# A change to a kernel

A Trainium2 kernel in raw Bass. Each change is traced through the code before it is run; then its result is given, and at the end why.

## The inputs

From the reference program:

~~~python
D_MODEL = 1024
BATCH = 1
SEQ = 256
DEPTH = 2
ATTN_HEADS = 4
HEAD_DIM = 64
ATTN_W = ATTN_HEADS * 2 * HEAD_DIM
ROT_DIM = HEAD_DIM // 4
ROPE_THETA = 500000.0
Q_BLOCK = 128
CONV_W = 512
CONV_K = 31
D_FF = ((int(math.ceil(8 * D_MODEL / 3)) + 255) // 256) * 256
N_BRANCH = 2
Q_OFF = 0
K_OFF = Q_OFF + ATTN_W
V_OFF = K_OFF + ATTN_W
C_OFF = V_OFF + ATTN_W
G_OFF = C_OFF + 2 * CONV_W
N_IN = G_OFF + N_BRANCH * D_MODEL
N_MOD = 6
DEPTH_2 = 1
POOL_WIDTH = D_MODEL // 2
POOL_WINDOWS = (2, 4, 8, 16)
POOL_GROUPS = len(POOL_WINDOWS)
POOL_GC = POOL_WIDTH // POOL_GROUPS
ATTN_HEADS_2 = (D_MODEL // 2) // HEAD_DIM
ATTN_WIDTH = ATTN_HEADS_2 * HEAD_DIM
MOBA_BLOCK = 256
MOBA_TOPK = 3
QUERY_CHUNK = 64
ROT_DIM_2 = HEAD_DIM // 4
IN_WIDTH = 2 * POOL_WIDTH + 4 * ATTN_WIDTH + N_BRANCH * D_MODEL
EPS = 1e-6
CHUNK = 64
D_MIX = D_MODEL
CONV_GROUPS = 8
CONV_GROUP_DIM = 64
W_CONV = CONV_GROUPS * CONV_GROUP_DIM
CONV_K_3 = 3
LRU_HEADS = 8
LRU_HEAD_DIM = 64
LRU_CONV_K = 4
def setup_inputs(seed=0):
    out = dict(first_inputs(seed))
    for name, value in second_inputs(seed + 1).items():
        if name != "x":
            out[name + "_2"] = value
    for name, value in third_inputs(seed + 2).items():
        if name != "x":
            out[name + "_3"] = value
    return out
def setup_inputs(seed=0):
    import zlib
    import numpy as np
    out = dict(_drawn_inputs(seed))
    spreads = {}
    factors = {'conv_ln_g': 3.943,
     'b_ada_2': 3.833,
     'norm_final_3': 8.089,
     'lru_ba_3': 18.063,
     'lru_bx_3': 3.463,
     'lambda_q2': 2.707,
     'subln_g': 5.196,
     'conv_ln_b': 6.854,
     'norm2_g': 2.85,
     'g_norm_2': 3.162,
     'pool_scale_2': 2.843}
    for name, (base, spread) in spreads.items():
        noise = np.random.default_rng([zlib.crc32(name.encode()), seed]).standard_normal(out[name].shape)
        drawn = base * np.exp(spread * noise) if base else spread * noise
        out[name] = __import__('jax').numpy.asarray(drawn.astype(out[name].dtype))
    for name, factor in factors.items():
        out[name] = (out[name] * factor).astype(out[name].dtype)
    return out
~~~

## The kernel

This version passes the check below. Parts that the changes do not touch are left out, as marked.

~~~python
import math
from contextlib import ExitStack
import concourse.bass as bass
from concourse import mybir
ALU = mybir.AluOpType
ACT = mybir.ActivationFunctionType
AX = mybir.AxisListType
F32 = mybir.dt.float32
F32R = mybir.dt.float32r
I32 = mybir.dt.int32
P = 128
D = 1024
KD = D // P
S = 256
T = S // P
W = 512
KW = W // P
NT = 512
RAW = 6
SPL = 3
AHEAD = 2
FB = 256
# ... lines 23 to 26 left out
E = 8
# ... lines 28 to 35 left out
COL = {}
for _name, _rows in PARAM_ROWS:
    COL[_name] = sum(COL_ROWS for _, COL_ROWS in PARAM_ROWS[:len(COL)])
# ... lines 39 to 41 left out
    ident = np.eye(P, dtype=np.float32)
# ... lines 43 to 48 left out
    before = (np.arange(P)[:, None] < np.arange(P)[None, :]).astype(np.float32)
    iota = np.broadcast_to(np.arange(P, dtype=np.float32), (P, P))
# ... lines 51 to 59 left out
    square = np.stack([ident, rot, tri, before, iota, misc], 1).reshape(P, 6 * P)
# ... lines 61 to 70 left out
        self.count = {"act": 0, "dve": 0}
# ... lines 72 to 78 left out
        for src in sources:
# ... lines 80 to 101 left out
def build(nc, a, out):
# ... lines 103 to 111 left out
        for t, half in (HALVES_FIRST if n == 0 else TILES_FIRST) if splits else ():
            plan.split(f"norm{n}.{t}{half}")
    def plan_linear(name, w, cols, evac, n0=0, rows=KD, unsplit=False):
# ... lines 115 to 141 left out
        def gu(s, k):
            return [(slice(0, 1024), tiles(gate)[:, k:k + 4, s * FB:(s + 1) * FB]),
                    (slice(1024, 2048), tiles(up)[:, k:k + 4, s * FB:(s + 1) * FB])]
        def dn(s):
            return halves(tiles(down)[:, 2 * s:2 * s + 2, :], D)
# ... lines 147 to 153 left out
        for i, src in enumerate(ffn_sources(gate, up, down, steps)):
# ... lines 155 to 170 left out
        for ch, src in enumerate(column_chunks(w, 2048)):
# ... lines 172 to 254 left out
    MOE0 = len(plan.chunks)
# ... lines 256 to 264 left out
    def freed_by_rests(n):
        return n + 1 - sum(1 for m in UNSPLIT if PLACE[m] <= n)
    STEPS3 = F3 // FB
    PER = 3 * STEPS3
    assert PER % RAW == 0 and PER % SPL == 0
    ctx = ExitStack()
    with ctx:
        def sb(name, shape, dt=F32):
            return ctx.enter_context(nc.sbuf_tensor(name, shape, dt))
        sems = {}
        def sem(name):
            if name not in sems:
                sems[name] = ctx.enter_context(nc.semaphore(name))
            return sems[name]
        raw = sb("raw", [P, RAW, 2048])
# ... lines 280 to 282 left out
        xn = sb("xn", [P, T, D])
        hT = sb("hT", [P, KD, S])
        hTh = sb("hTh", [P, KD, S], F32R)
        hTl = sb("hTl", [P, KD, S], F32R)
        cst = sb("cst", [P, 6, P])
        ident, rot, tri, before, iota = (cst[:, i, :] for i in range(5))
        freq = cst[:, 5, 0:2]
        ones = sb("ones", [P, P])
        prm = sb("prm", [P, PARAM_TILES * P])
        trig = sb("trig", [P, 2, S])
        gbc = sb("gbc", [P, 2, D])
# ... lines 294 to 300 stand in the diff
        sm = sb("sm", [P, 288])
        pair = [ctx.enter_context(nc.psum_tensor(f"pair{i}", [P, 2, 512], F32)) for i in range(3)]
        tb = [ctx.enter_context(nc.psum_tensor(f"tb{i}", [P, 512], F32)) for i in range(2)]
# ... lines 304 to 306 left out
        conv = aw[:, 2048:3072].rearrange("p (g s) -> p g s", s=S)
# ... lines 308 to 311 left out
        ss, rstd = sm[:, 0:2], sm[:, 2:4]
# ... lines 313 to 327 left out
        pos = sm[:, 128:144].rearrange("p (t e) -> p t e", t=T)
        comb = sm[:, 144:160].rearrange("p (t e) -> p t e", t=T)
        sel = sm[:, 160:176].rearrange("p (t e) -> p t e", t=T)
# ... lines 331 to 343 left out
            def did(self, ins):
                self.n += 1
                ins.then_inc(self.sem, 1)
            def now(self):
                self.eng.wait_ge(self.sem, self.n)
        class At:
            def __init__(self, k, turn=0, per=0):
                self.k, self.turn, self.per = k, turn, per
                self.place = PLACE[k] if k < MOE0 else k + NMOD
                self.raw, self.split = self.place % RAW, k % SPL
            def next(self, d=1):
                return At(self.k + d, self.turn, self.per)
            def heads(self):
                return self.turn * self.per + split_chunks(self.k)
            def count(self, d=0):
                return self.turn * self.per + (self.k + 1 + d)
            def placed(self, d=0):
                return self.turn * self.per + freed_by_rests(self.place + d)
            def landed(self):
                return self.turn * (32 * self.per // RAW) + 32 * (self.place // RAW + 1)
# ... lines 364 to 366 left out
        landed = [sem(f"chunk_landed{i}") for i in range(RAW)]
        heads_done, rests_done, chunk_used = sem("heads_done"), sem("rests_done"), sem("chunk_used")
        job_done, evac = sem("job_done"), {"act": sem("evac_act"), "dve": sem("evac_dve")}
# ... lines 370 to 374 left out
        def col8(name, l):
            return pcol(name, 8 * l, 8)
        def jobs_done(name):
            n = plan.jobs[name][0]
            return sum(1 for m in plan.order[:n + 1] if not plan.jobs[m][2])
# ... lines 380 to 388 left out
        EXPERT_BANKS = pair
        def over(ap, shape, axis):
            return ap.unsqueeze(axis).to_broadcast(shape)
        DENSE = [(0, F1 // FB), (1, F1 // FB), (2, F3 // FB)]
        STEP0 = {0: 0, 1: F1 // FB, 2: 2 * (F1 // FB), 3: 2 * (F1 // FB) + F3 // FB}
# ... lines 394 to 408 left out
        G = gat[:, :, :].rearrange("p t n -> p (t n)")
        upu = G[:, 0:KW * (3 + S)].rearrange("p (g s) -> p g s", s=3 + S)
        lru_a = G[:, 1036:2060].rearrange("p (g s) -> p g s", s=S)
        lru_t = G[:, 2060:3084].rearrange("p (g s) -> p g s", s=S)
        aw4 = [aw[:, i * 1024:(i + 1) * 1024].rearrange("p (g s) -> p g s", s=S) for i in range(3)]
        kq = [qkv[:, i, :].rearrange("p (g s) -> p g s", s=S) for i in range(3)]
        praw = aw[:, 1024:1024 + PARAM_TILES * P].rearrange("p (c n) -> p c n", n=P)
# ... lines 416 to 426 stand in the diff
        FFN_SUMS = {(0, 2): ((0, 5, 0), (0, 5, 1)), (0, 4): ((1, 3),), (0, 5): ((1, 4),), (0, 7): ((1, 2, 0), (1, 2, 1)),
                    (0, 9): ((1, 0),), (0, 10): ((1, 1),),
                    (1, 4): ((1, 5, 0), (1, 5, 1)), (1, 5): ((2, 0),), (1, 7): ((2, 1),), (1, 8): ((2, 2, 0), (2, 2, 1))}
        def accumulator(n):
            k, j = SLICES[n]
            if (k, j) == (0, 3):
                return xn[:, 1, :]
# ... lines 434 to 446 left out
        def _(sp):
            sp.dma_start(praw, a["params"].rearrange("(c p) n -> p c n", p=P)).then_inc(sem("params_landed"), 16)
            sp.dma_start(cst[:, :, :], a["square"].rearrange("p (c n) -> p c n", n=P)).then_inc(sem("const_landed"), 16)
            def load(place, waited, landed_sem, parts, freed=rests_done):
                wait(sp, freed, waited)
                for part, src in parts:
                    dst = raw[:, place % RAW, part]
                    if len(src.shape) == 3:
                        dst = dst.rearrange("p (k n) -> p k n", n=src.shape[2])
                    sp.dma_start(dst, src).then_inc(landed_sem, 16)
            for n, (_, _, parts) in enumerate(plan.seq):
                if n == 2:
                    sp.dma_start(x[:, :, :], a["x"][0].rearrange("(t p) n -> p t n", p=P)).then_inc(sem("x_landed"), 16)
                there = [k for k in UNSPLIT if PLACE[k] == n - RAW]
                if there:
                    load(n, there[0] + 1, landed[n % RAW], parts, freed=chunk_used)
                else:
                    load(n, freed_by_rests(n - RAW), landed[n % RAW], parts)
            eg = a["moe_w_gate_3"][0].rearrange("e (c p) n -> p (e c) n", p=P)
# ... lines 466 to 500 stand in the diff
            pool.memset(ones[:, :], 1.0).then_inc(sem("ones_ready"), 1)
            own.did(pool.memset(upad[:, :, :], 0.0))
            own.now()
            pool.sem_inc(sem("pads_zero"), 1)
            for i, name in enumerate(("lambda_q1", "lambda_k1", "lambda_q2", "lambda_k2")):
                pool.dma_start(lamrow[:, i, :, 0:64], a[name].unsqueeze(0)).then_inc(sem("lambdas_landed"), 16)
            pool.dma_start(posi, a["positions"][0:1, :].to_broadcast([P, S])).then_inc(sem("positions_landed"), 16)
            def gate_bias(k, j):
                src = a["ada_b"][k:k + 1, :] if k < 2 else a["b_ada_2"][0:1, :]
                pool.dma_start(gbc[:, j // 3, :], src[:, j * D:(j + 1) * D].to_broadcast([P, D])).then_inc(sem(f"gate_bias{k}_{j}"), 16)
# ... lines 511 to 519 left out
            pool.dma_start(angle, a["rows"][4:5, :].to_broadcast([P, S])).then_inc(sem("angle_landed"), 16)
            pool.wait_ge(sem("block_done"), 1)
            pool.wait_ge(htl_ready, plan.splits["norm4.11"])
            pool.dma_start(invcnt, a["rows"][0:4, :].unsqueeze(0).to_broadcast([P, 4, S])).then_inc(sem("pool_landed"), 16)
            pool.dma_start(wgrp, a["w_pool_grp_2"][0].rearrange("g c d -> c g d")).then_inc(sem("pool_landed"), 16)
            pool.wait_ge(job_done, jobs_done("pool"))
            pool.dma_start(gbc[:, 1, :], a["g_final_2"].unsqueeze(0).to_broadcast([P, D])).then_inc(sem("final_g_landed"), 16)
            pool.wait_ge(sem("block_done"), 2)
            pool.dma_start(gbc[:, 1, :], a["norm_final_3"].unsqueeze(0).to_broadcast([P, D])).then_inc(sem("final_g_landed"), 16)
            pool.dma_start(wrt, a["w_router_3"][0].rearrange("(k p) e -> p k e", p=P)).then_inc(sem("router_landed"), 16)
            own.did(pool.memset(gbc[:, 0, :], 0.0))
            own.now()
            for l in range(2):
                if l == 1:
                    pool.wait_ge(job_done, jobs_done("lrui0"))
                for i, name in enumerate(("lru_wa_3", "lru_wx_3")):
# ... lines 536 to 541 stand in the diff
        @block.scalar
        def _(act):
            own = Ops(act, "act_own")
            fed = [0]
            tally = {"squared": 0, "half": 0, "mean": 0, "scaled": 0}
            def make_head(c):
                act.wait_ge(landed[c.raw], c.landed())
                wait(act, chunk_used, c.count(-SPL))
                act.activation(head[:, c.split, :], raw[:, c.raw, :], ACT.Copy).then_inc(heads_done, 1)
# ... lines 551 to 565 left out
            def square(src, col):
                width, n = src.shape[-1], tally["squared"]
                wait(act, sem("squared"), n - (1 if width == NT else 0))
                out_ = junk[:, n % 2 * NT:n % 2 * NT + NT] if width == NT else junk
                act.activation(out_, src, ACT.Square, scale=D ** -0.5, accum_out=col).then_inc(sem("squared"), 1)
                tally["squared"] += 1
            def half_squares(t, j, twice):
                cols = slice(j * NT, (j + 1) * NT)
# ... lines 574 to 731 left out
            def silu_gate(c, s, nt, b, banks):
                act.wait_ge(chunk_used, c.count())
                src = banks[0][:, 0:T, 0:FB] if nt == T else banks[0][:, b:b + 1, 0:FB]
                act.activation(sg[:, 0:nt, :], src, ACT.Silu).then_inc(sem("silu_ready"), 1)
            def turned_head(s, nt):
                act.wait_ge(turned, s + 1)
                act.activation(aTh[:, :, 0:nt * P], tb[0][:, :].rearrange("p (k s) -> p k s", k=2)[:, :, 0:nt * P],
                               ACT.Copy).then_inc(ath_ready, 1)
            def ffn_step(c, s, nt, b, banks):
                make_head(c.next(2))
                turned_head(s, nt)
                make_head(c.next(3))
                silu_gate(c.next(1), s + 1, nt, b, banks)
                make_head(c.next(4))
# ... lines 746 to 827 left out
            for l in range(2):
# ... lines 829 to 845 left out
                act.activation(lru_t, lru_t, ACT.Sqrt, scale=-1.0).then_inc(sem("b_root"), 1)
# ... lines 847 to 854 left out
                    ffn(*DENSE[2])
                    norm_of_ffn(7, *DENSE[2])
# ... lines 857 to 897 stand in the diff
        def _(dve):
            own = Ops(dve, "dve_own")
            did, now = own.did, own.now
            fed = [0]
            tally = {"squared": 0, "half": 0, "root": 0, "tile0": 0, "y": 0, "mean": 1}
            seen = [0]
            last_mod = [0]
            def make_rest(c):
                dve.wait_ge(heads_done, c.heads())
                dve.tensor_tensor(rest[:, c.split, :], raw[:, c.raw, :], head[:, c.split, :].bitcast(F32),
                                  ALU.subtract).then_inc(rests_done, 1)
# ... lines 909 to 1012 left out
            def rest_turned(n, t, half):
                toks, ks = slice(t * P, (t + 1) * P), slice(4 * half, 4 * half + 4)
# ... lines 1015 to 1018 left out
            def add_half(y, t, j, gate, g):
                cols = slice(j * NT, (j + 1) * NT)
# ... lines 1021 to 1035 left out
            def norm_of_product(n, name, gate, scale, shift, g=None, taken=((), ())):
# ... lines 1037 to 1043 left out
                dve.wait_ge(sem("half_changed"), tally["half"])
                dve.sem_inc(evac["dve"], 1)
# ... lines 1046 to 1051 left out
                for part in taken[1]:
                    mod_take(*part)
# ... lines 1054 to 1060 stand in the diff
                    rest_turned(n, 0, 0)
                dve.wait_ge(chunk_used, last_chunk(f"{name}.1") + 1)
                add_half(ps[:, 1:2, :], 1, 1, gate, g)
                dve.wait_ge(sem("half_changed"), tally["half"])
                dve.sem_inc(evac["dve"], 1)
                if n != 8:
                    rest_turned(n, 0, 1)
                else:
# ... lines 1069 to 1075 stand in the diff
                evac_turned(n, 1, 1, scale, shift)
                if n != 8:
                    rest_turned(n, 1, 0)
                    rest_turned(n, 1, 1)
                else:
                    dve.wait_ge(sem("hT_ready"), len(plan.splits) + 4)
                    dve.sem_inc(evac["dve"], 1)
# ... lines 1083 to 1297 left out
            def gated_hidden(s, nt, b, banks):
                dve.wait_ge(sem("silu_ready"), s + 1)
                up = banks[0][:, 0:T, FB:2 * FB] if nt == T else banks[0][:, b:b + 1, FB:2 * FB]
                dve.tensor_tensor(act_[:, 0:nt, :], sg[:, 0:nt, :], up, ALU.mult).then_inc(act_ready, 1)
            def turned_rest(s, nt):
                dve.wait_ge(ath_ready, s + 1)
                dve.tensor_tensor(aTl[:, :, 0:nt * P], tb[0][:, :].rearrange("p (k s) -> p k s", k=2)[:, :, 0:nt * P],
                                  aTh[:, :, 0:nt * P].bitcast(F32), ALU.subtract).then_inc(atl_ready, 1)
            def ffn_step(c, s, nt, b, banks):
                make_rest(c.next(2))
                turned_rest(s, nt)
                make_rest(c.next(3))
                gated_hidden(s + 1, nt, b, banks)
                make_rest(c.next(4))
# ... lines 1312 to 1547 left out
            dve.sem_inc(sem("chosen"), 1)
            did(dve.tensor_tensor(m2, m2, m1, ALU.subtract))
            now()
            dve.sem_inc(sem("gap_ready"), 1)
            dve.wait_ge(sem("ranks_done"), 1)
            did(dve.tensor_copy(pos.rearrange("p t e -> p (t e)"), tb[1][:, 32:48]))
# ... lines 1554 to 1601 stand in the diff
            did(dve.reciprocal(m1, m1))
            now()
            did(dve.tensor_tensor(m2, m2, m1, ALU.mult))
            now()
            for t in range(T):
                did(dve.tensor_scalar(comb[:, t, :], first8[:, t, :], m1[:, t:t + 1], None, ALU.mult))
            now()
            for t in range(T):
# ... lines 1610 to 1616 stand in the diff
            now()
            did(dve.tensor_reduce(rstd[:, 0:1], w8[:, 0, :], AX.X, ALU.max))
            now()
# ... lines 1620 to 1639 stand in the diff
            dve.tensor_scalar(ss, ss, 1.0 / D, 1e-6, ALU.mult, ALU.add).then_inc(sem("last_mean_square"), 1)
            dve.wait_ge(sem("last_root"), 1)
            did(dve.reciprocal(rstd, rstd))
            now()
            dve.wait_ge(sem("final_g_landed"), 48)
            for t in range(T):
                ins = dve.scalar_tensor_tensor(out=xn[:, t, :], in0=x[:, t, :], scalar=rstd[:, t:t + 1], in1=gbc[:, 1, :],
# ... lines 1647 to 1649 left out
        def _(pe):
# ... lines 1651 to 1658 left out
            def linear(name, cols, turn=False, splits=(), k0=0, attn=None):
                for j in range(cols // NT):
# ... lines 1661 to 1664 left out
                    for ch in range(nch):
# ... lines 1666 to 1672 left out
                        for k in range(4):
# ... lines 1674 to 1676 left out
                            first, last = ch == 0 and k == 0, ch == nch - 1 and k == 3
# ... lines 1678 to 1682 left out
                            else:
                                wcols = slice(k * NT, (k + 1) * NT)
                                for t in range(T):
                                    toks = slice(t * P, (t + 1) * P)
# ... lines 1687 to 1833 left out
            def turn_hidden(s, nt):
                pe.wait_ge(act_ready, s + 1)
                wait(pe, atl_ready, s)
                for t in range(nt):
                    for k in range(2):
                        ins = pe.transpose(tb[0][:, k * S + t * P:k * S + (t + 1) * P], act_[:, t, k * P:(k + 1) * P], ident)
                ins.then_inc(turned, 1)
            def down(c, s, tiles_, first, last, banks, used=True):
                pe.wait_ge(rests_done, c.placed())
                pe.wait_ge(atl_ready, s + 1)
                for k in range(2):
                    for t in tiles_:
                        toks = slice(t * P, (t + 1) * P)
                        for n in range(2):
                            wcols = slice(k * D + n * NT, k * D + (n + 1) * NT)
                            ins = three(banks[1 + t][:, n, :], aTh[:, k, toks], aTl[:, k, toks], head[:, c.split, wcols],
                                        rest[:, c.split, wcols], first and k == 0, last and k == 1)
                if used:
                    ins.then_inc(chunk_used, 1)
# ... lines 1853 to 1863 left out
            def ffn_step(c, s, tiles_, first, b, lag, banks, sums=()):
                gate_up(c, s + 1, 0, tiles_, b, s + 1 - lag, banks)
                turn_hidden(s, len(tiles_))
                for part in sums[0:1]:
                    mod_sum(*part)
                gate_up(c.next(1), s + 1, 1, tiles_, b, None, banks)
                for part in sums[1:2]:
                    mod_sum(*part)
                down(c.next(2), s, tiles_, first, False, banks)
# ... lines 1873 to 1991 left out
            for half in range(2):
                pe.wait_ge(sem("hT_ready"), len(plan.splits) + 3 + half)
                logits(1, range(4 * half, 4 * half + 4))
            pe.wait_ge(sem("chosen"), 1)
            both = sel.rearrange("p t e -> p (t e)")
            pe.matmul(tb[1][:, 32:48], before, both, start=True, stop=True)
            pe.matmul(tb[1][:, 48:64], ones[:, :], both, start=True, stop=True).then_inc(sem("ranks_done"), 1)
            pe.wait_ge(sem("xn_ready"), 2)
            def gather(count):
                pe.wait_ge(sem("picks_ready"), count)
                for k in range(KD):
                    for t in range(T):
                        ins = pe.matmul(pair[2][:, k // 4, (k % 4) * P:(k % 4 + 1) * P], xn[:, t, k * P:(k + 1) * P], ptok[:, t, :],
# ... lines 2005 to 2010 stand in the diff
                for n in range(2):
                    for k in range(2):
                        wcols = slice(k * D + n * NT, k * D + (n + 1) * NT)
# ... lines 2014 to 2058 stand in the diff
          "lru_wa_3", "lru_wx_3", "w_out_3", "ffn_w_gate_3", "ffn_w_up_3", "ffn_w_down_3", "w_router_3",
          "moe_w_gate_3", "moe_w_up_3", "moe_w_down_3"]
def kernel(**inputs):
# ... lines 2062 to 2065 left out
    square, rows = shape_constants()
# ... lines 2067 to 2078 left out
~~~

## The check

Each version is built for the chip and then run in the instruction-level simulator with its race detector on. The run must end, and the outputs must be finite and agree with the reference within bounds. A version can fail by a data race, a semaphore race, a deadlock, NaN or inf, wrong values, a read of memory that it has not written, or a refusal by the build. The simulator fills memory that was never written with NaN and refuses most reads of bytes that still belong to an earlier tile.

## Change 1, to the kernel above

~~~diff
--- before.py
+++ after.py
@@ -294,7 +294,9 @@
         aTh = sb("aTh", [P, 2, S], F32R)
         aTl = sb("aTl", [P, 2, S], F32R)
         qkv = sb("qkv", [P, 3, 1024])
+        gat_at = nc.sbuf_base
         gat = sb("gat", [P, T, 2048])
+        y_parts = nc.alloc_sbuf_tensor_at("y_parts", [P, 2, D], F32R, offset=gat_at)
         upad = sb("upad", [P, KW, 30 + S])
         aw = sb("aw", [P, 3072])
         oT = sb("oT", [P, KW, S])
@@ -416,11 +418,9 @@
         lamrow = xn[0:1, 0, 0:512].rearrange("p (a l n) -> p a l n", a=4, l=2)
         angle = aw[:, S:2 * S]
         ptok = aw[:, 0:256].rearrange("p (t n) -> p t n", t=T)
-        token_weight = aw[:, 256:256 + T]
-        slot_weight = aw[:, 260:261]
         pslot = aTh[:, :, P:S]
-        y_hi, y_lo = hTh[:, :, P:S], hTl[:, :, P:S]
-        xe = G[:, 0:1024].rearrange("p (k s) -> p k s", s=P)
+        y_hi, y_lo = y_parts[:, 0, :], y_parts[:, 1, :]
+        gain = gbc[:, 0, :]
         PADS = 30
         lam_init = [0.8 - 0.6 * math.exp(-0.3 * l) for l in range(2)]
         final_g = gat[:, 1, D:2 * D]
@@ -466,35 +466,35 @@
             eu = a["moe_w_up_3"][0].rearrange("e (c p) n -> p (e c) n", p=P)
             ed = a["moe_w_down_3"][0].rearrange("e (c p) n -> p (e c) n", p=P)
             KF = F3 // P
-            def load_expert(it, e):
-                def gu(k, s, r):
-                    cols = slice(s * FB, (s + 1) * FB)
-                    c = At(MOE0 + k, it, PER)
-                    load(c.place, c.placed(-RAW), landed[c.raw], [(slice(0, 1024), eg[:, bass.ds(e * KD + 4 * r, 4), cols]),
-                                                                  (slice(1024, 2048), eu[:, bass.ds(e * KD + 4 * r, 4), cols])])
-                def dn(k, s):
-                    c = At(MOE0 + k, it, PER)
-                    load(c.place, c.placed(-RAW), landed[c.raw], [(slice(0, D), ed[:, bass.ds(e * KF + 2 * s, 1), :]),
-                                                                  (slice(D, 2 * D), ed[:, bass.ds(e * KF + 2 * s + 1, 1), :])])
-                gu(0, 0, 0)
-                gu(1, 0, 1)
-                for s in range(STEPS3 - 1):
-                    gu(2 + 3 * s, s + 1, 0)
-                    gu(3 + 3 * s, s + 1, 1)
-                    dn(4 + 3 * s, s)
-                dn(PER - 1, STEPS3 - 1)
-            with sp.Fori(0, E) as e:
-                load_expert(e, e)
+            def gate_and_up(c, e, s, r):
+                cols = slice(s * FB, (s + 1) * FB)
+                load(c.place, c.placed(-RAW), landed[c.raw], [(slice(0, 1024), eg[:, bass.ds(e * KD + 4 * r, 4), cols]),
+                                                              (slice(1024, 2048), eu[:, bass.ds(e * KD + 4 * r, 4), cols])])
+            def down_rows(c, e, s):
+                load(c.place, c.placed(-RAW), landed[c.raw], [(slice(0, D), ed[:, bass.ds(e * KF + 2 * s, 1), :]),
+                                                              (slice(D, 2 * D), ed[:, bass.ds(e * KF + 2 * s + 1, 1), :])])
+            gate_and_up(At(MOE0), 0, 0, 0)
+            gate_and_up(At(MOE0 + 1), 0, 0, 1)
+            for it in range(E):
+                for s in range(STEPS3):
+                    c = At(MOE0 + it * PER + 2 + 3 * s)
+                    e, after = (it, s + 1) if s + 1 < STEPS3 else (it + 1, 0)
+                    if e < E:
+                        gate_and_up(c, e, after, 0)
+                        gate_and_up(c.next(1), e, after, 1)
+                    down_rows(c.next(2) if e < E else c, it, s)
             sp.wait_ge(sem("windows_ready"), 1)
             more = sp.value_load(wins[0:1, 0:1], min_val=0, max_val=1)
             with sp.If(more):
                 with sp.Fori(0, E) as e:
-                    load_expert(e + E, e)
-            for k in range(2):
-                c = At(MOE0 + k)
-                sp.wait_ge(rests_done, more * (E * PER) + (E * PER + freed_by_rests(c.place - RAW)))
-                for j in range(2):
-                    sp.dma_start(raw[:, c.raw, 8 * j:8 * j + 8], a["square"][:, 8 * j:8 * j + 8]).then_inc(landed[c.raw], 16)
+                    at = At(MOE0 + E * PER, e, PER)
+                    gate_and_up(at, e, 0, 0)
+                    gate_and_up(at.next(1), e, 0, 1)
+                    for s in range(STEPS3 - 1):
+                        gate_and_up(at.next(2 + 3 * s), e, s + 1, 0)
+                        gate_and_up(at.next(3 + 3 * s), e, s + 1, 1)
+                        down_rows(at.next(4 + 3 * s), e, s)
+                    down_rows(at.next(PER - 1), e, STEPS3 - 1)
         @block.gpsimd
         def _(pool):
             own = Ops(pool, "pool_own")
@@ -536,6 +536,8 @@
                     src = a[name][l].rearrange("(g h) i j -> h i g j", h=2)
                     for h in range(2):
                         pool.dma_start(wbd[64 * h:64 * h + 64, i, :, 64 * h:64 * h + 64], src[h]).then_inc(sem("lru_landed"), 16)
+            pool.wait_ge(job_done, jobs_done("lrui1"))
+            pool.dma_start(gain, a["params"][COL["norm_ffn_3"] + KD:COL["norm_ffn_3"] + 2 * KD, :].rearrange("k n -> (k n)").unsqueeze(0).to_broadcast([P, D])).then_inc(sem("gain_landed"), 16)
             pool.wait_ge(sem("block_done"), 3)
             pool.dma_start(out[0].rearrange("(t p) n -> p t n", p=P), xn[:, :, :]).then_inc(sem("out_stored"), 16)
             pool.wait_ge(sem("out_stored"), 16)
@@ -857,41 +859,66 @@
             act.wait_ge(sem("gap_ready"), 1)
             act.activation(m2, m2, ACT.Exp).then_inc(sem("gap_exp"), 1)
             feed(MOE0 + 2)
-            def gathered_head(count):
+            def rows_head(count, b):
                 for n in range(2):
-                    act.wait_ge(sem("gathered"), count * 2 + (n - 1))
-                    act.activation(hTh[:, 4 * n:4 * n + 4, 0:P], xe[:, 4 * n:4 * n + 4, :], ACT.Copy).then_inc(sem("xe_head"), 1)
-            def y_head(n):
-                act.activation(y_hi[:, 4 * n:4 * n + 4, :], pair[1][:, n, :].rearrange("p (k s) -> p k s", s=P), ACT.Copy,
-                               scale=slot_weight).then_inc(sem("y_head"), 1)
-            def expert(it, window):
-                s0 = it * STEPS3 + STEP0[3]
-                at = At(MOE0, it, PER)
-                make_head(at.next(2))
-                make_head(at.next(3))
-                act.wait_ge(sem("picks_turned"), it + 1)
-                act.activation(slot_weight, tb[1][:, 256:257], ACT.Copy)
+                    act.wait_ge(sem("gather_done"), count * 2 + (n - 1))
+                    act.activation(hTh[:, 4 * n:4 * n + 4, b * P:(b + 1) * P], pair[2][:, n, :].rearrange("p (k s) -> p k s", s=P),
+                                   ACT.Copy).then_inc(sem("xe_head"), 1)
+            def y_head(count, used):
+                for n in range(2):
+                    act.wait_ge(sem("y_half") if n == 0 else chunk_used, count if n == 0 else used)
+                    act.activation(y_hi[:, n * NT:(n + 1) * NT], pair[1][:, n, :], ACT.Copy).then_inc(sem("y_head"), 1)
+            def slots(count):
+                act.wait_ge(sem("picks_turned"), count)
                 act.activation(pslot, tb[1][:, 0:256].rearrange("p (t n) -> p t n", t=T), ACT.Copy).then_inc(sem("slots_ready"), 1)
-                silu_gate(at.next(1), s0, 1, 0, EXPERT_BANKS)
-                for s in range(STEPS3 - 1):
-                    ffn_step(at.next(2 + 3 * s), s0 + s, 1, (s + 1) % 2, EXPERT_BANKS)
-                turned_head(s0 + (STEPS3 - 1), 1)
-                make_head(at.next(PER + 1))
-                act.wait_ge(sem("slots_ready"), it + 1)
-                act.wait_ge(sem("y_half"), it + 1)
-                y_head(0)
-                gathered_head(it + (window + 2))
-                act.wait_ge(chunk_used, at.next(PER - 1).count())
-                y_head(1)
-            gathered_head(1)
-            with act.Fori(0, E) as e:
-                expert(e, 0)
+            rows_head(1, 0)
+            make_head(At(MOE0 + 2))
+            make_head(At(MOE0 + 3))
+            silu_gate(At(MOE0 + 1), STEP0[3], 1, 0, EXPERT_BANKS)
+            for it in range(E):
+                for s in range(STEPS3):
+                    c, g = At(MOE0 + it * PER + 2 + 3 * s), STEP0[3] + it * STEPS3 + s
+                    if s == 0 and it > 0:
+                        y_head(it, c.count(-1))
+                    if s == 6:
+                        if it > 0:
+                            act.wait_ge(sem("scattered"), 2 * it)
+                        slots(it + 1)
+                    if s == 9 and it < E - 1:
+                        rows_head(it + 2, (it + 1) % 2)
+                    last = it == E - 1 and s >= STEPS3 - 2
+                    if not (last and s == STEPS3 - 1):
+                        make_head(c.next(2))
+                    turned_head(g, 1)
+                    if last and s == STEPS3 - 2:
+                        make_head(c.next(3))
+                        silu_gate(c.next(1), g + 1, 1, (s + 1) % 2, EXPERT_BANKS)
+                    elif not last:
+                        make_head(c.next(3))
+                        silu_gate(c.next(1), g + 1, 1, (s + 1) % 2, EXPERT_BANKS)
+                        make_head(c.next(4))
+            y_head(E, At(MOE0 + E * PER - 1).count())
             act.wait_ge(sem("windows_ready"), 1)
             more = act.value_load(wins[0:1, 0:1], min_val=0, max_val=1)
             with act.If(more):
-                gathered_head(E + 2)
                 with act.Fori(0, E) as e:
-                    expert(e + E, 1)
+                    at, g = At(MOE0 + E * PER, e, PER), e * STEPS3 + (STEP0[3] + E * STEPS3)
+                    rows_head(e + (E + 1), 0)
+                    act.wait_ge(sem("scattered"), e * 2 + 2 * E)
+                    slots(e + (E + 1))
+                    for j in range(4):
+                        make_head(at.next(j))
+                    silu_gate(at.next(1), g, 1, 0, EXPERT_BANKS)
+                    for s in range(STEPS3 - 1):
+                        c = at.next(2 + 3 * s)
+                        make_head(c.next(2))
+                        turned_head(g + s, 1)
+                        make_head(c.next(3))
+                        silu_gate(c.next(1), g + (s + 1), 1, (s + 1) % 2, EXPERT_BANKS)
+                        if s < STEPS3 - 2:
+                            make_head(c.next(4))
+                    turned_head(g + (STEPS3 - 1), 1)
+                    y_head(e + (E + 1), at.next(PER - 1).count())
             act.wait_ge(sem("last_mean_square"), 1)
             act.activation(rstd, ss, ACT.Sqrt).then_inc(sem("last_root"), 1)
         @block.vector
@@ -1054,7 +1081,9 @@
                 scale_diagonal(0, None if g is None else base + 6)
                 tally["squared"] += 4 * per
                 if n == 8:
-                    dve.tensor_scalar(xn[:, 0, :], x[:, 0, :], rstd[:, 0:1], None, ALU.mult).then_inc(sem("xn_ready"), 1)
+                    dve.wait_ge(sem("gain_landed"), 16)
+                    dve.scalar_tensor_tensor(out=xn[:, 0, :], in0=x[:, 0, :], scalar=rstd[:, 0:1], in1=gain,
+                                             op0=ALU.mult, op1=ALU.mult).then_inc(sem("xn_ready"), 1)
                 evac_turned(n, 0, 0, scale, shift)
                 evac_turned(n, 0, 1, scale, shift)
                 if n != 8:
@@ -1069,7 +1098,8 @@
                     dve.sem_inc(evac["dve"], 1)
                 scale_diagonal(1, None if g is None else base + 8)
                 if n == 8:
-                    dve.tensor_scalar(xn[:, 1, :], x[:, 1, :], rstd[:, 1:2], None, ALU.mult).then_inc(sem("xn_ready"), 1)
+                    dve.scalar_tensor_tensor(out=xn[:, 1, :], in0=x[:, 1, :], scalar=rstd[:, 1:2], in1=gain,
+                                             op0=ALU.mult, op1=ALU.mult).then_inc(sem("xn_ready"), 1)
                 if n != 8:
                     feed(last_chunk(f"{name}.1") + 3)
                 evac_turned(n, 1, 0, scale, shift)
@@ -1554,48 +1584,26 @@
             now()
             did(dve.tensor_tensor(pos[:, 1, :], pos[:, 1, :], tb[1][:, 48:56], ALU.add))
             now()
-            def pick(column):
+            def pick(place, chosen):
                 for t in range(T):
-                    ins = dve.tensor_scalar(ptok[:, t, :], iota, column(128 + E * t), column(160 + E * t), ALU.is_equal, ALU.mult)
+                    ins = dve.tensor_scalar(ptok[:, t, :], iota, place[:, t, :], chosen[:, t, :], ALU.is_equal, ALU.mult)
                 ins.then_inc(sem("picks_ready"), 1)
-            def y_rest(it, n):
-                ks = slice(4 * n, 4 * n + 4)
-                dve.wait_ge(sem("y_head"), it * 2 + (n + 1))
-                dve.scalar_tensor_tensor(out=y_lo[:, ks, :], in0=pair[1][:, n, :].rearrange("p (k s) -> p k s", s=P), scalar=slot_weight,
-                                         in1=y_hi[:, ks, :].bitcast(F32), op0=ALU.mult, op1=ALU.subtract).then_inc(sem("y_rest"), 1)
-            def gathered_rest(count, between=None):
-                ks = [slice(4 * n, 4 * n + 4) for n in range(2)]
-                for n in range(2):
-                    dve.wait_ge(sem("gather_done"), count * 2 + (n - 1))
-                    dve.tensor_tensor(xe[:, ks[n], :], pair[2][:, n, :].rearrange("p (k s) -> p k s", s=P),
-                                      over(col8("norm_ffn_3", 1)[:, ks[n]], [P, 4, P], 2), ALU.mult).then_inc(sem("gathered"), 1)
-                if between:
-                    between()
+            def rows_rest(count, b):
                 for n in range(2):
                     dve.wait_ge(sem("xe_head"), count * 2 + (n - 1))
-                    dve.tensor_tensor(hTl[:, ks[n], 0:P], xe[:, ks[n], :], hTh[:, ks[n], 0:P].bitcast(F32), ALU.subtract).then_inc(sem("xe_rest"), 1)
-            def expert(it, e, window):
-                s0 = it * STEPS3 + STEP0[3]
-                for t in range(T):
-                    ins = dve.tensor_scalar(token_weight[:, t:t + 1], ones[:, 0:1], comb[:, t, bass.ds(e, 1)], None, ALU.mult)
-                ins.then_inc(sem("weights_ready"), 1)
-                dve.wait_ge(sem("picks_turned"), it + 1)
-                pick(lambda c: sm[:, bass.ds(e + (c + 1), 1)])
-                at = At(MOE0, it, PER)
-                make_rest(at.next(2))
-                make_rest(at.next(3))
-                gated_hidden(s0, 1, 0, EXPERT_BANKS)
-                for s in range(STEPS3 - 1):
-                    ffn_step(at.next(2 + 3 * s), s0 + s, 1, (s + 1) % 2, EXPERT_BANKS)
-                turned_rest(s0 + (STEPS3 - 1), 1)
-                make_rest(at.next(PER + 1))
-                gathered_rest(it + (window + 2), lambda: y_rest(it, 0))
-                y_rest(it, 1)
-                for t in range(T):
-                    dve.wait_ge(sem("scattered"), it * 2 + (t + 1))
-                    dve.tensor_tensor(x[:, t, :], x[:, t, :], pair[2 - t][:, :, :].rearrange("p b n -> p (b n)"),
-                                      ALU.add).then_inc(sem("scatter_added"), 1)
-            pick(lambda c: sm[:, c:c + 1])
+                    ks, toks = slice(4 * n, 4 * n + 4), slice(b * P, (b + 1) * P)
+                    dve.tensor_tensor(hTl[:, ks, toks], pair[2][:, n, :].rearrange("p (k s) -> p k s", s=P), hTh[:, ks, toks].bitcast(F32),
+                                      ALU.subtract).then_inc(sem("xe_rest"), 1)
+            def y_rest(count):
+                for n in range(2):
+                    dve.wait_ge(sem("y_head"), count * 2 + (n - 1))
+                    cols = slice(n * NT, (n + 1) * NT)
+                    dve.tensor_tensor(y_lo[:, cols], pair[1][:, n, :], y_hi[:, cols].bitcast(F32), ALU.subtract).then_inc(sem("y_rest"), 1)
+            def add_scattered(count, t, src, weight):
+                dve.wait_ge(sem("scattered"), count * 2 + (t - 1))
+                dve.scalar_tensor_tensor(out=x[:, t, :], in0=src[:, :, :].rearrange("p b n -> p (b n)"), scalar=weight, in1=x[:, t, :],
+                                         op0=ALU.mult, op1=ALU.add).then_inc(sem("scatter_added"), 1)
+            pick(pos[:, :, 0:1], sel[:, :, 0:1])
             dve.wait_ge(sem("gap_exp"), 1)
             did(dve.tensor_scalar(m1, m2, 1.0, None, ALU.add))
             now()
@@ -1610,7 +1618,7 @@
                 did(dve.scalar_tensor_tensor(out=comb[:, t, :], in0=o8[:, t, :], scalar=m2[:, t:t + 1], in1=comb[:, t, :], op0=ALU.mult, op1=ALU.add))
             now()
             feed(MOE0 + 2)
-            gathered_rest(1)
+            rows_rest(1, 0)
             did(dve.tensor_copy(w8.rearrange("p t e -> p (t e)"), tb[1][:, 48:64]))
             now()
             did(dve.tensor_tensor(w8[:, 0, :], w8[:, 0, :], w8[:, 1, :], ALU.add))
@@ -1620,20 +1628,62 @@
             did(dve.tensor_scalar(wins[0:1, 0:1], rstd[0:1, 0:1], float(P), None, ALU.is_gt))
             now()
             dve.sem_inc(sem("windows_ready"), 1)
-            dve.sem_inc(sem("scatter_added"), 2)
-            with dve.Fori(0, E) as e:
-                expert(e, e, 0)
+            make_rest(At(MOE0 + 2))
+            make_rest(At(MOE0 + 3))
+            gated_hidden(STEP0[3], 1, 0, EXPERT_BANKS)
+            for it in range(E):
+                for s in range(STEPS3):
+                    c, g = At(MOE0 + it * PER + 2 + 3 * s), STEP0[3] + it * STEPS3 + s
+                    if s == 0 and it > 0:
+                        y_rest(it)
+                    if s == 2 and it > 0:
+                        add_scattered(it, 0, pair[2], comb[:, 0, it - 1:it])
+                    if s == 4 and it > 0:
+                        add_scattered(it, 1, pair[2], comb[:, 1, it - 1:it])
+                    if s == 6 and it < E - 1:
+                        dve.wait_ge(sem("picks_turned"), it + 1)
+                        pick(pos[:, :, it + 1:it + 2], sel[:, :, it + 1:it + 2])
+                    if s == 9 and it < E - 1:
+                        rows_rest(it + 2, (it + 1) % 2)
+                    last = it == E - 1 and s >= STEPS3 - 2
+                    if not (last and s == STEPS3 - 1):
+                        make_rest(c.next(2))
+                    turned_rest(g, 1)
+                    if last and s == STEPS3 - 2:
+                        make_rest(c.next(3))
+                        gated_hidden(g + 1, 1, (s + 1) % 2, EXPERT_BANKS)
+                    elif not last:
+                        make_rest(c.next(3))
+                        gated_hidden(g + 1, 1, (s + 1) % 2, EXPERT_BANKS)
+                        make_rest(c.next(4))
+            y_rest(E)
+            for t in range(T):
+                add_scattered(E, t, pair[2 - t], comb[:, t, E - 1:E])
             more = dve.value_load(wins[0:1, 0:1], min_val=0, max_val=1)
             with dve.If(more):
-                dve.wait_ge(sem("scatter_added"), 2 * E + 2)
-                dve.tensor_scalar(pos.rearrange("p t e -> p (t e)"), pos.rearrange("p t e -> p (t e)"), -float(P), None,
-                                  ALU.add).then_inc(sem("window_moved"), 1)
-                dve.wait_ge(sem("window_moved"), 1)
-                pick(lambda c: sm[:, c:c + 1])
-                gathered_rest(E + 2)
+                did(dve.tensor_scalar(pos.rearrange("p t e -> p (t e)"), pos.rearrange("p t e -> p (t e)"), -float(P), None, ALU.add))
+                now()
                 with dve.Fori(0, E) as e:
-                    expert(e + E, e, 1)
-            dve.wait_ge(sem("scatter_added"), more * (2 * E) + (2 * E + 2))
+                    at, g = At(MOE0 + E * PER, e, PER), e * STEPS3 + (STEP0[3] + E * STEPS3)
+                    dve.wait_ge(sem("picks_turned"), e + E)
+                    pick(pos[:, :, bass.ds(e, 1)], sel[:, :, bass.ds(e, 1)])
+                    rows_rest(e + (E + 1), 0)
+                    for j in range(4):
+                        make_rest(at.next(j))
+                    gated_hidden(g, 1, 0, EXPERT_BANKS)
+                    for s in range(STEPS3 - 1):
+                        c = at.next(2 + 3 * s)
+                        make_rest(c.next(2))
+                        turned_rest(g + s, 1)
+                        make_rest(c.next(3))
+                        gated_hidden(g + (s + 1), 1, (s + 1) % 2, EXPERT_BANKS)
+                        if s < STEPS3 - 2:
+                            make_rest(c.next(4))
+                    turned_rest(g + (STEPS3 - 1), 1)
+                    y_rest(e + (E + 1))
+                    for t in range(T):
+                        add_scattered(e + (E + 1), t, pair[2 - t], comb[:, t, bass.ds(e, 1)])
+            dve.wait_ge(sem("scatter_added"), more * (2 * E) + 2 * E)
             for t in range(T):
                 did(dve.tensor_tensor_reduce(xn[:, t, :], x[:, t, :], x[:, t, :], 1.0, 0.0, ALU.mult, ALU.add, ss[:, t:t + 1]))
             now()
@@ -2005,6 +2055,25 @@
                                         start=t == 0, stop=t == 1)
                     if k % 4 == 3:
                         ins.then_inc(sem("gather_done"), 1)
+            def turn_picks():
+                for t in range(T):
+                    ins = pe.transpose(tb[1][:, t * P:(t + 1) * P], ptok[:, t, :], ident)
+                ins.then_inc(sem("picks_turned"), 1)
+            def scatter(count, t, n, out_):
+                cols = slice(n * NT, (n + 1) * NT)
+                pe.wait_ge(sem("y_head"), count * 2 + (n - 1))
+                pe.matmul(out_[:, n, :], pslot[:, t, :], y_hi[:, cols], start=True, stop=False)
+                pe.wait_ge(sem("y_rest"), count * 2 + (n - 1))
+                ins = pe.matmul(out_[:, n, :], pslot[:, t, :], y_lo[:, cols], start=False, stop=True)
+                if n == 1:
+                    ins.then_inc(sem("scattered"), 1)
+            def scatter_both(count):
+                pe.wait_ge(sem("slots_ready"), count)
+                for n in range(2):
+                    for t in range(T):
+                        if t == 1:
+                            pe.wait_ge(sem("y_rest"), count * 2 + (n - 1))
+                        scatter(count, t, n, pair[2 - t])
             def expert_last_down(c, s):
                 pe.wait_ge(rests_done, c.placed())
                 pe.wait_ge(atl_ready, s + 1)
@@ -2014,45 +2083,69 @@
                         ins = three(pair[1][:, n, :], aTh[:, k, 0:P], aTl[:, k, 0:P], head[:, c.split, wcols],
                                     rest[:, c.split, wcols], False, k == 1)
                     ins.then_inc(chunk_used if n == 1 else sem("y_half"), 1)
-            def expert(it, window):
-                s0 = it * STEPS3 + STEP0[3]
-                at = At(MOE0, it, PER)
-                pe.wait_ge(sem("xe_rest"), it * 2 + (2 * window + 1))
-                gate_up(at, s0, 0, (0,), 0, s0 - 1, EXPERT_BANKS)
-                pe.wait_ge(sem("windows_ready"), 1)
-                pe.wait_ge(sem("weights_ready"), it + 1)
-                for t in range(T):
-                    pe.transpose(tb[1][:, t * P:(t + 1) * P], ptok[:, t, :], ident)
-                for t in range(T):
-                    ins = pe.matmul(tb[1][:, 256:257], ptok[:, t, :], token_weight[:, t:t + 1], start=t == 0, stop=t == T - 1)
-                ins.then_inc(sem("picks_turned"), 1)
-                pe.wait_ge(sem("xe_rest"), it * 2 + (2 * window + 2))
-                gate_up(at.next(1), s0, 1, (0,), 0, None, EXPERT_BANKS)
-                pe.wait_ge(sem("scatter_added"), it * 2 + 2)
-                for s in range(STEPS3 - 1):
-                    ffn_step(at.next(2 + 3 * s), s0 + s, (0,), s == 0, (s + 1) % 2, 1, EXPERT_BANKS)
-                turn_hidden(s0 + (STEPS3 - 1), 1)
-                gather(it + (window + 2))
-                expert_last_down(at.next(PER - 1), s0 + (STEPS3 - 1))
-                pe.wait_ge(sem("gathered"), it * 2 + (2 * window + 4))
-                for n in range(2):
-                    ks = slice(4 * n, 4 * n + 4)
-                    for t in range(T):
-                        pe.wait_ge(sem("y_head") if t == 0 else sem("y_rest"), it * 2 + (n + 1))
-                        pe.matmul(pair[2 - t][:, n, :], pslot[:, t, :], y_hi[:, ks, :], start=True, stop=False)
-                        pe.wait_ge(sem("y_rest"), it * 2 + (n + 1))
-                        ins = pe.matmul(pair[2 - t][:, n, :], pslot[:, t, :], y_lo[:, ks, :], start=False, stop=True)
-                        if n == 1:
-                            ins.then_inc(sem("scattered"), 1)
+            def side_work(it, s):
+                if s == 1 and it > 0:
+                    pe.wait_ge(sem("slots_ready"), it)
+                    for n in range(2):
+                        scatter(it, 0, n, pair[2])
+                if s == 3 and it > 0:
+                    pe.wait_ge(sem("scatter_added"), 2 * it - 1)
+                    for n in range(2):
+                        scatter(it, 1, n, pair[2])
+                if s == 5:
+                    pe.wait_ge(sem("windows_ready"), 1)
+                    if it > 0:
+                        pe.wait_ge(sem("slots_ready"), it)
+                    pe.wait_ge(sem("picks_ready"), it + 1)
+                    turn_picks()
+                if s == 8 and it < E - 1:
+                    if it > 0:
+                        pe.wait_ge(sem("scatter_added"), 2 * it)
+                    gather(it + 2)
+            g0 = STEP0[3]
             gather(1)
-            with pe.Fori(0, E) as e:
-                expert(e, 0)
+            pe.wait_ge(sem("xe_rest"), 1)
+            gate_up(At(MOE0), g0, 0, (0,), 0, g0 - 1, EXPERT_BANKS)
+            pe.wait_ge(sem("xe_rest"), 2)
+            gate_up(At(MOE0 + 1), g0, 1, (0,), 0, None, EXPERT_BANKS)
+            for it in range(E):
+                for s in range(STEPS3):
+                    c, g = At(MOE0 + it * PER + 2 + 3 * s), g0 + it * STEPS3 + s
+                    e = it if s + 1 < STEPS3 else it + 1
+                    b, half = (s + 1) % 2, e % 2
+                    if e < E:
+                        if e > it:
+                            pe.wait_ge(sem("xe_rest"), 2 * e + 2)
+                        gate_up(c, g + 1, 0, (half,), b - half, g, EXPERT_BANKS)
+                    turn_hidden(g, 1)
+                    if e < E:
+                        gate_up(c.next(1), g + 1, 1, (half,), b - half, None, EXPERT_BANKS)
+                    side_work(it, s)
+                    if s == 0 and it > 0:
+                        pe.wait_ge(sem("y_rest"), 2 * it)
+                    if s < STEPS3 - 1:
+                        down(c.next(2), g, (0,), s == 0, False, EXPERT_BANKS)
+                    else:
+                        expert_last_down(c.next(2) if e < E else c, g)
+            scatter_both(E)
             more = pe.value_load(wins[0:1, 0:1], min_val=0, max_val=1)
             with pe.If(more):
-                pe.wait_ge(sem("scatter_added"), 2 * E + 2)
-                gather(E + 2)
                 with pe.Fori(0, E) as e:
-                    expert(e + E, 1)
+                    at, g = At(MOE0 + E * PER, e, PER), e * STEPS3 + (g0 + E * STEPS3)
+                    pe.wait_ge(sem("scatter_added"), e * 2 + 2 * E)
+                    gather(e + (E + 1))
+                    pe.wait_ge(sem("slots_ready"), e + E)
+                    turn_picks()
+                    pe.wait_ge(sem("xe_rest"), e * 2 + (2 * E + 1))
+                    gate_up(at, g, 0, (0,), 0, g - 1, EXPERT_BANKS)
+                    pe.wait_ge(sem("xe_rest"), e * 2 + (2 * E + 2))
+                    gate_up(at.next(1), g, 1, (0,), 0, None, EXPERT_BANKS)
+                    for s in range(STEPS3 - 1):
+                        ffn_step(at.next(2 + 3 * s), g + s, (0,), s == 0, (s + 1) % 2, 1, EXPERT_BANKS)
+                    turn_hidden(g + (STEPS3 - 1), 1)
+                    expert_last_down(at.next(PER - 1), g + (STEPS3 - 1))
+                    pe.wait_ge(sem("xe_rest"), e * 2 + (2 * E + 2))
+                    scatter_both(e + (E + 1))
 INPUTS = ["x", "positions", "ada_w", "ada_b", "w_in", "lambda_q1", "lambda_k1", "lambda_q2", "lambda_k2",
           "w_attn_o", "w_conv_o", "w_out", "w_ffn_in", "w_ffn_out", "final_g", "w_ada_2", "b_ada_2", "w_in_2",
           "w_pool_grp_2", "w_pool_up_2", "w_attn_up_2", "w_out_2", "g_final_2", "norm_final_3", "w_in_3",
~~~

### Trace

1. Hunks in order.
 - `y_parts` `[P,2,D]` F32R is placed at `gat_at`, under `gat`. `y_hi`/`y_lo` move there from the second halves of `hTh`/`hTl`. `gain` is `gbc[:,0,:]`. `token_weight`, `slot_weight` and `xe` go.
 - sp: expert loads become one static chunk stream, and the second window stays in `Fori`. The two dummy loads go.
 - pool: one DMA into `gain`, semaphore `gain_landed`.
 - act: `rows_head`, `y_head`, `slots`, an unrolled loop, a window loop.
 - dve: `xn` is multiplied by `gain`. New `rows_rest`, `y_rest` and `add_scattered`; `comb` now weights the addition.
 - pe: `turn_picks`, `scatter`, `scatter_both`, `side_work`; gather and scatter share `pair[2]`.

2. Does `y_parts` destroy live data? It covers G columns 0..2047. `upu` is 0..1035, `lru_a` 1036..2059, and `final_g` begins at 3072. The LRU views are used before the MoE, and the first write is `y_head(1)`, after the first half of the first expert's last down. Both halves are written as F32R by ACT and DVE before PE reads them: `scatter` waits `y_head`, then `y_rest`. The `gat_at` offset is taken just before `sb("gat")`; 8 KiB lies inside 16 KiB.

3. Does the `gain` DMA overwrite something live? `gbc[:,0,:]` is memset to zero before the `wbd` DMAs. The view behind `wbd` is on left-out lines; its shape there, 2 × 4 × 128 = 1024, fits. Its second fill waits `jobs_done("lrui0")`, and the gain fill waits `jobs_done("lrui1")`, the matching point one layer later. DVE waits `gain_landed` ≥ 16 before reading, and pool has nothing else to serve until `block_done` 3, so no cycle. The source rows `COL+KD..COL+2KD` are layer 1, the same eight columns as `col8("norm_ffn_3", 1)`. Gain on `xn` replaces the multiplication formerly made into `xe`.

4. Chunk numbering. sp loads relative chunks 0, 1, then per step c=2+3s: gate c, c+1, down c+2. At the last step of expert 0, c=PER-1: the next expert's gates are PER-1 and PER, and the down is PER+1. Expert 1, step 0, has c=PER+2. PE asks for the same: `gate_up(c)`, `gate_up(c.next(1))`, `down` or `expert_last_down(c.next(2))`. For the final step c=E·PER-1 and the down takes c itself. Total E·PER, as before.
 Heads and rests: 2, 3 up front, then c+2, c+3, c+4, which is 4, 5, 6, then 7, 8, 9. In the last expert, step STEPS3-2 makes E·PER-2 and E·PER-1 and the last step makes none. Nothing is missing, and the removed dummy loads have no consumer left.
 In the window, heads 0..3 come first and head 3 waits for chunk 0 used, which PE's first gate gives. The loop ends at 3·STEPS3-1 = PER-1.

5. Do the side jobs deadlock? Middle trip, it=3.
 - ACT s=0: `y_head(3, c.count(-1))` waits `y_half` ≥ 3 and the use of chunk 3·PER+1, expert 2's last down, already issued by PE. DVE then does `y_rest(3)`. PE s=0 waits `y_rest` ≥ 6 before writing `pair[1]` again; its gates' heads and rests up to c+1 already exist.
 - PE s=1: `slots_ready` ≥ 3, given at it=2, s=6; scatter gives `scattered`=5. DVE s=2 waits 5 and raises `scatter_added` to 5.
 - PE s=3 waits 2·3-1=5; `scattered`=6. DVE s=4 gives 6.
 - PE s=5: `slots_ready` ≥ 3, `picks_ready` ≥ 4 (initial pick plus it=0,1,2). `picks_turned`=4.
 - ACT s=6 waits `scattered` ≥ 6 and `picks_turned` ≥ 4; DVE s=6 picks, `picks_ready`=5.
 - PE s=8: `scatter_added` ≥ 6, then gather(5) waits 5. ACT and DVE s=9 take it; PE waits `xe_rest` ≥ 10 at e=4.
 Each of these waits points at an earlier step or, at s=0 and s=9, at a job that opens the same step on ACT or DVE. The assert makes STEPS3 even, so bank parity carries on at 0. The steps used need STEPS3 ≥ 10; F3's value is left out.

6. First trip: it=0 s=5 waits `windows_ready`, which follows DVE's read of `tb[1][:,48:64]`, so `turn_picks` cannot overwrite the ranks early. `slots(1)` needs no `scattered`. gather(2) needs no `scatter_added`, because PE already waited `xe_rest` 2, so both banks of `pair[2]` were read.

7. Last trip: does `scatter_both(E)` overwrite `pair[2]` before addition 2(E-1)? `side_work` at s=8 skips its wait for it=E-1. PE however waits for `rests_done` of rests that DVE issues after that s=4 addition; the Trainium skill's VectorE queue is strict FIFO, and a held completion of a later rest covers the earlier read. Suspicion closed. `pair[1]`: t=1 waits `y_rest`, n by n; ACT on bank 1 beside PE on bank 0 is different banks, which the Trainium skill's PSUM page permits.

8. Buffer reuse. `ptok`: rewritten after `picks_turned`, and gather of the old picks precedes that transpose on PE. `pslot` is `aTh[:,:,P:S]`, while expert hidden data uses 0:P; ACT's `scattered` wait guards it. `y_hi` in `y_head(it)` is written after `scattered` ≥ 2(it-1); `y_lo` after the additions that waited the same. `hTh` halves alternate by `e % 2`, and the half being filled was last read by expert it-1, finished by an earlier `chunk_used`.

9. `gate_up` with `(half,)` and `b - half`: half=1, b=0 passes -1. Its body is left out. `silu_gate` reads bank b, so the call suits an index b+t; the dense form, tiles 0 and 1 with b=0 read as banks 0:T, agrees with that.

10. Values. `pslot` is the unweighted 0/1 transpose, out is [token, 512], and `comb[:, t, e]` is a per-token pointer scalar, so weight once. One PSUM input with SBUF `x`: legal by the Trainium skill's rule on PSUM inputs. Final wait: 14 additions in the loop plus 2 make 16 = 2E; with the window 4E. The initial increment of 2 is gone and the counts are shifted everywhere.

11. Window: `picks_turned` ≥ e+8 holds at e=0; pick makes e+9; gather(e+9) waits that; `slots(e+9)` waits `scattered` ≥ 2e+16. `pos` is reduced under `now()`.

12. Forecast: no fault followed. The riskiest new access is gather and scatter sharing `pair[2]`, closed by `scatter_added` and `xe_rest`; the residue is the unseen `gate_up` index and the `wbd` view.

Verdict before the run: it passes the check (chance of passing: 77 in 100).

### Result

The version deadlocked.

~~~text
DeadlockException: Deadlock detected!
simulate(): machine quiescent with 8 timeline(s) still parked — deadlock:
  Core 0: DVE waits for an instruction of its own.
  The program has branches, so an instruction said to be still to come may never run.
  Core 0: DVE is stuck at I-9749 (TensorScalarPtr, kernel.py:1690): dve_own (Sem186) is 674 and must be >= 675. DVE I-9751 (Reciprocal, kernel.py:1692) would add 1, but comes 1 instruction after this wait, on the same engine.
  Core 0: PE is stuck at I-23473 (EventSemaphore): barrier_Pool_Activation_PE_DVE_SP_release (Sem97) is 0 and must be >= 1. PL I-23480 (EventSemaphore) would add 4, but comes 4 instructions after I-2446, where PL is stuck.
  Core 0: ACT is stuck at I-5751 (Activation, kernel.py:923): last_mean_square (Sem184) is 0 and must be >= 1. DVE I-9749 (TensorScalarPtr, kernel.py:1690) would add 1, but DVE is stuck at it.
  Core 0: PL is stuck at I-2446 (DMACopy, kernel.py:542): block_done (Sem135) is 2 and must be >= 3. DVE I-9755 (TensorScalarPtr, kernel.py:1696) would add 1, but comes 4 instructions after I-9749, where DVE is stuck.
  Core 0: SP is stuck at I-23477 (EventSemaphore): barrier_Pool_Activation_PE_DVE_SP_release (Sem97) is 0 and must be >= 1. PL I-23480 (EventSemaphore) would add 4, but comes 4 instructions after I-2446, where PL is stuck.
~~~

## Trying a fix

DVE waits for `dve_own` ≥ 675 at the `tensor_scalar(ss, ss, ...)` that feeds `last_mean_square`, and the semaphore is 674. `Ops.did` adds to `self.n` while the program is built; the chip adds only when the instruction runs. The change put `did(...)` and `now()` around the shift of `pos` inside `dve.If(more)`. With the branch not taken, that increment never arrives, but every later `now()` still counts it. The next increment, the `reciprocal`, stands after the wait. ACT waits for `last_mean_square` and Pool for `block_done` 3, both behind DVE; PE and SP wait at the closing barrier. The shift needs its own completion wait without touching the shared count: a semaphore used only inside the branch, as `window_moved` was before. Other printed branch bodies hold no `did`.

~~~diff
--- before.py
+++ after.py
@@ -1662,6 +1662,7 @@
             more = dve.value_load(wins[0:1, 0:1], min_val=0, max_val=1)
             with dve.If(more):
-                did(dve.tensor_scalar(pos.rearrange("p t e -> p (t e)"), pos.rearrange("p t e -> p (t e)"), -float(P), None, ALU.add))
-                now()
+                dve.tensor_scalar(pos.rearrange("p t e -> p (t e)"), pos.rearrange("p t e -> p (t e)"), -float(P), None,
+                                  ALU.add).then_inc(sem("window_moved"), 1)
+                dve.wait_ge(sem("window_moved"), 1)
                 with dve.Fori(0, E) as e:
                     at, g = At(MOE0 + E * PER, e, PER), e * STEPS3 + (STEP0[3] + E * STEPS3)
~~~

With the branch skipped, built count and semaphore agree at every later `now()`; with it taken, `window_moved` orders the shift before the picks. The earlier kernel had this semaphore, so one more should fit. The static loop had already been passed when DVE stopped, since its `scatter_added` wait lies before the stuck line. What remains is the closing norm, the store and the comparison of values, where a wrong weight or index could still show. Chance of passing: 90 in 100.

The patched version passed the check.

The pass confirms that the missing increment was the fault and that the closing norm, store and values agree. The patch cures it and gives up nothing: the shift of `pos` is still waited for before the picks. No printed line shows another place to mend. The shortfall of one says that the branch was skipped, so the second-window code, the two patched statements included, likely did not run; the patched version was not run on a chip.

## Why change 1 failed

The rule: a count kept while the kernel is built is a reachable target only if each path to the next wait adds to the semaphore at least as much as was counted. It comes from `did`, which does `self.n += 1` when the Python line is traced, and `now()`, which waits for that `self.n`. Before the change the shift raised `window_moved`, waited for only inside the branch.

A chip would hang too whenever the branch is skipped, since the wait is unsatisfiable; the Trainium skill's page on debugging hangs names that cause (not run).

The trace in hindsight. Step 11 stopped short. It says "`pos` is reduced under `now()`" and checks the window only as if it were entered. The skipped branch was never followed through the instructions after it.

The printed `did` and `now` show that the counter belongs to the build and the increment to the run. The final `dve.wait_ge(sem("scatter_added"), more * (2 * E) + 2 * E)` scales its target by `more`, which shows that counts crossing this branch need care. Following `more` = 0 to the next `now()` gives a target one above what can arrive.

Step 10 recounted `scatter_added` for both branch outcomes, 2E and 4E, but no step did so for `dve_own`. Step 12's "no fault followed" rested on that untraced path. The sum 14 + 2 = 16 in step 10 and the chunk numbering in step 4 hold.

To carry over. When a change moves a build-time counted increment into a runtime branch, follow the skipped branch to the next wait on that semaphore and compare its target with what was really added.
